# A change to a kernel

A Trainium2 kernel in raw Bass. Each change is traced through the code before it is run; then its result is given, and at the end why.

## The inputs

From the reference program:

~~~python
D_MODEL = 1024
BATCH = 1
SEQ = 2048
DEPTH = 1
DEC_BATCH = 1
DEC_SEQ = 64
PAST_LEN = 4096
CHUNK = 64
MIX_WIDTH = D_MODEL
A_WIDTH = MIX_WIDTH // 2
A_HEAD_DIM = 64
A_HEADS = A_WIDTH // A_HEAD_DIM
A_KV_HEADS = A_HEADS // 4
A_GROUP = A_HEADS // A_KV_HEADS
A_KV_WIDTH = A_KV_HEADS * A_HEAD_DIM
WINDOW = 128
WIN_CHUNKS = WINDOW // CHUNK
ROT_DIM = A_HEAD_DIM // 4
ROPE_THETA = 500000.0
M_WIDTH = MIX_WIDTH - A_WIDTH
M_HEADS = 4
M_HEAD_DIM = M_WIDTH // M_HEADS
CONV_WIDTH = 4
N_GROUPS = 4
EXPERTS_PER_GROUP = 8
N_EXPERTS = N_GROUPS * EXPERTS_PER_GROUP
TOP_K_INNER = 2
D_EXPERT = D_MODEL // 2
MOE_BLOCK = 128
EPS = 1e-6
SPLIT_SIZES = (A_WIDTH, A_KV_WIDTH, A_KV_WIDTH, 2 * M_WIDTH, M_WIDTH, M_HEADS, M_HEADS, M_WIDTH)
SPLIT_OFFSETS = tuple(int(o) for o in np.cumsum(SPLIT_SIZES)[:-1])
D_IN = sum(SPLIT_SIZES)
kernel_name = 'stream_hybrid_swa_sink_mlstm_hmoe_step'
~~~

The reference program's inputs, by name, type and shape:

~~~text
x_prompt: float32 [1, 2048, 1024]
x_sample: float32 [1, 64, 1024]
c_prompt: float32 [1, 1024]
c_sample: float32 [1, 1024]
cache_win_k: float32 [1, 1, 128, 2, 64]
cache_win_v: float32 [1, 1, 128, 2, 64]
state_conv: float32 [1, 1, 3, 1024]
state_C: float32 [1, 1, 4, 128, 128]
state_n: float32 [1, 1, 4, 128]
state_m: float32 [1, 1, 4]
w_ada: float32 [1, 1024, 6144]
b_ada: float32 [1, 6144]
g_norm_mix: float32 [1, 1024]
g_norm_ffn: float32 [1, 1024]
w_in: float32 [1, 1024, 2824]
attn_sinks: float32 [1, 8]
conv_w: float32 [1, 4, 1024]
conv_b: float32 [1, 1024]
b_igate: float32 [1, 4]
b_fgate: float32 [1, 4]
g_mhnorm: float32 [1, 512]
w_out: float32 [1, 1024, 1024]
w_router_group: float32 [1, 1024, 4]
b_router_group: float32 [1, 4]
w_router_expert: float32 [1, 1024, 32]
b_router_expert: float32 [1, 32]
w_exp_gate: float32 [1, 32, 1024, 512]
w_exp_up: float32 [1, 32, 1024, 512]
w_exp_down: float32 [1, 32, 512, 1024]
g_final: float32 [1024]
~~~

## The kernel

This version passes the check below. Parts that the changes do not touch are left out, as marked.

~~~python
from contextlib import ExitStack
import concourse.bass as bass
from concourse import mybir
F32 = mybir.dt.float32
I32 = mybir.dt.int32
U32 = mybir.dt.uint32
ALU = mybir.AluOpType
ACT = mybir.ActivationFunctionType
AX = mybir.AxisListType
P = 128
D = 1024
KT = D // P
SEQ, DEC, PAST = 2048, 64, 4096
NPT = SEQ // P
NT = NPT + 1
SAMPLE = NT - 1
# ... lines 17 to 21 left out
MH, MD = 4, 128
CW = 4
NG, EPG = 4, 8
NE = NG * EPG
# ... lines 26 to 28 left out
NB = NE * CAP
SLOTS = NB * P
TRASH = 2 * NT * P
EPS = 1e-6
# ... lines 33 to 39 stand in the diff
    def __call__(self, ins):
        self.n += 1
        ins.then_inc(self.s, 1)
        self.eng.wait_ge(self.s, self.base + self.n)
def has(t):
    return not isinstance(t, int) or 0 <= t < NT
# ... lines 46 to 63 left out
def past(v):
    return not isinstance(v, int) or v > 0
def upto(v):
    return min(v, NT) if isinstance(v, int) else v
def build(nc, a, o):
    with ExitStack() as ctx:
        def sb(name, shape, dt=F32):
            return ctx.enter_context(nc.sbuf_tensor(name, shape, dt))
        def dram(name, shape):
            return nc.dram_tensor(name, shape, F32, kind="Internal").ap()
        S, spare = {}, {}
        def sem(name):
            if name not in S:
                S[name] = ctx.enter_context(nc.semaphore(name))
            return S[name]
# ... lines 79 to 101 left out
        iotas = sb("iotas", [P, NG + 2 * NE])
# ... lines 103 to 119 left out
        xr = sb("xr", [P, D])
# ... lines 121 to 124 left out
        og = sb("og", [P, MH, MD])
# ... lines 126 to 130 left out
        smf = sm[:, :, :].rearrange("p a b -> p (a b)")
        yf = y[:, :, :].rearrange("p a b -> p (a b)")
# ... lines 133 to 135 left out
        kTs = sb("kTs", [P, P])
# ... lines 137 to 142 stand in the diff
        C_s = sb("C_sa", [P, MH, MD + 1])
        mix = sb("mix", [P, D])
        mT = sb("mT", [P, KT, P])
        num = sb("num", [P, MH, MD + 1])
# ... lines 147 to 157 left out
        nr = sb("nr", [P, 8])
# ... lines 159 to 180 left out
        xg, xT, aT, eT, yrow = xr, hT, qT, wT, mix
        f_r = [[big[:, (4 * i + j) * D:(4 * i + j + 1) * D] for j in range(4)] for i in range(2)]
        f_g = [sb("f_g0", [P, 2]), sb("f_g1", [P, 2])]
        b0 = ctx.enter_context(nc.psum_tensor("b0", [P, 512], F32))
        b1 = ctx.enter_context(nc.psum_tensor("b1", [P, 512], F32))
        b2 = ctx.enter_context(nc.psum_tensor("b2", [P, 512], F32))
        b34 = ctx.enter_context(nc.psum_tensor("b34", [P, 1024], F32))
        b56 = ctx.enter_context(nc.psum_tensor("b56", [P, 1024], F32))
        b7 = ctx.enter_context(nc.psum_tensor("b7", [P, 512], F32))
# ... lines 190 to 203 left out
        def _(sp):
# ... lines 205 to 262 left out
            def load_x(t, p):
                if isinstance(t, int) and t == 0:
                    return
                if past(t):
                    sp.wait_ge(sem("g_n1"), t)
# ... lines 268 to 270 left out
            def load_rope(t, p):
                if past(t):
                    sp.wait_ge(sem("rope_ok"), t)
                move("rope_in", rope_t[:], a["rope"][rows(t), :])
# ... lines 275 to 290 left out
            def states(t, p):
                if isinstance(t, int) and t in (NPT - 1, SAMPLE):
                    s_ = "p" if t < NPT else "s"
                    sp.wait_ge(sem("state_ok"), 1 + (t == SAMPLE))
# ... lines 295 to 297 left out
            def stores(t, p):
                sp.wait_ge(sem("h2"), t + 1)
                move("st_done", x1_d[rows(t), :], xr[:])
                move("st_done", h2_d[rows(t), :], mix[:])
                if isinstance(t, int) and t == NPT - 1:
                    modrow(row_gate, 1, 2)
# ... lines 304 to 314 stand in the diff
                if has(t - 1):
# ... lines 316 to 318 left out
            def weights(e, k):
                for j, name in enumerate(("w_g", "w_u", "w_d")):
                    src = a[name][e] if isinstance(e, int) else a[name][bass.ds(e, 1), :, :]
                    pat = "(p k) n -> p (k n)" if isinstance(e, int) else "a (p k) n -> p (a k n)"
                    move(f"we_in{k}", we[k][j], src.rearrange(pat, p=P))
            sp.wait_ge(sem("g_o"), NT)
# ... lines 325 to 374 left out
            sp.wait_ge(sem("y_out0"), 16 * (NPT // 2 + 1))
            sp.wait_ge(sem("y_out1"), 16 * (NPT // 2))
# ... lines 377 to 381 left out
        def _(pool):
            st = Steps(pool, sem("pool_step"))
            def rotate(t, p):
                pool.wait_ge(sem("rope_in"), 16 * (t + 1))
                pool.wait_ge(sem("c_q"), t + 1)
# ... lines 387 to 394 left out
                pool.tensor_tensor(qk[:, :, 0:ROT], rt[:, 0, :, :], rt[:, 1, :, :], ALU.add).then_inc(sem("rope_ok"), 1)
                if past(t):
                    pool.wait_ge(sem("g_pv1"), t)
                apart(pool)
                pool.tensor_copy(vk[p][:], qkv[:, 10:12, :]).then_inc(sem("vk_ok"), 1)
            def scatter(t, p):
# ... lines 401 to 406 left out
                st(pool.tensor_scalar(tok_s[:, 1:2], tok_s[:, 0:1], float(NT * P), 0.0, ALU.add, ALU.add))
# ... lines 408 to 410 left out
                                            tok_s[:, k:k + 1], None).then_inc(sem("scat"), 16)
# ... lines 412 to 419 stand in the diff
            pool.wait_ge(sem("idx_ok"), 1)
            pool.wait_ge(sem("cnt_ok"), 1)
            pool.wait_ge(sem("st_done"), 32 * NT)
            with pool.Fori(0, NE) as e:
# ... lines 424 to 444 left out
        def _(act):
            st = Steps(act, sem("act_step"))
            A = nc.scalar.activation
            copy = ACT.Copy
            act.preload_act_table_set("natural_log_exp_and_others")
            act.wait_ge(sem("c_in"), 16)
# ... lines 451 to 461 stand in the diff
            def evac_q(t, p):
                act.wait_ge(sem("g_q"), t + 1)
                if past(t):
                    act.wait_ge(sem("g_tk"), t)
                if past(t):
                    act.wait_ge(sem("vk_ok"), t)
                if isinstance(t, int) and t == SAMPLE:
                    act.wait_ge(sem("kv_out"), 32)
                A(qkv[:, 0:8, :].rearrange("p a b -> p (a b)"), b2[:], copy).then_inc(sem("c_q"), 1)
            def evac_kv(t, p):
                act.wait_ge(sem("g_kv"), t + 1)
                A(qkv[:, 8:12, :].rearrange("p a b -> p (a b)"), b0[:, 0:256], copy).then_inc(sem("c_kv"), 1)
            def evac_c(i, bank):
                def f(t, p):
                    act.wait_ge(sem(f"g_qk{i}"), t + 1)
                    if past(t):
                        act.wait_ge(sem("conv_ok"), t)
                    A(cT[:, 4 * i:4 * i + 4, CW - 1:], bank[:].rearrange("p (a b) -> p a b", a=4), copy)\
                        .then_inc(sem(f"c_qk{i}"), 1)
                return f
            def evac_vm(t, p):
                act.wait_ge(sem("g_vm"), t + 1)
                if past(t):
                    act.wait_ge(sem("g_delta"), t)
                A(vmo[:, :, 0:MD], b1[:].rearrange("p (a b) -> p a b", a=MH), copy).then_inc(sem("c_vm"), 1)
            def evac_o(t, p):
# ... lines 488 to 498 stand in the diff
                A(gr[:, 2, :], gr[:, 2, :], ACT.Ln, bias=one_c[0:MH, 0:1]).then_inc(sem("f_log"), 1)
                m_in = m_sa if isinstance(t, int) and t == SAMPLE else m_st[1 - p]
                act.wait_ge(sem("gate_m"), t + 1)
                A(stk[32:32 + MH, :], stk[0:MH, :], ACT.Exp, bias=g1c[:, 0:1])
                A(stk[64:64 + MH, :], gr[:, 4, :], ACT.Exp, bias=m_in[:, 0:1], scale=-1.0)
                A(stk[96:96 + MH, :], gr[:, 5, :], ACT.Exp, scale=-1.0)
                A(g1c[:, 1:2], gr[:, 4, P - 1:P], ACT.Exp, bias=m_in[:, 0:1], scale=-1.0).then_inc(sem("gate_e"), 1)
            def kr(t, p):
                act.wait_ge(sem("g_kr"), t + 1)
                act.wait_ge(sem("c_cols"), t + 1)
                if isinstance(t, int) and t == SAMPLE:
                    act.wait_ge(sem("state_out"), 48)
                for h in range(MH):
                    last = A(kw[:, h, :], b56[:, h * MD:(h + 1) * MD], copy, scale=cols[:, 32 + h:33 + h])
                last.then_inc(sem("c_kw"), 1)
            def probs(j):
                def f(t, p):
                    act.wait_ge(sem(f"smax{j}"), t + 1)
                    for g in range(G):
                        A(sm[:, g, :], sm[:, g, :], ACT.Exp, bias=at4[:, 1, g:g + 1], scale=HD ** -0.5,
                          accum_out=at4[:, 2, g:g + 1])
                    A(at4[:, 3, :], at4[:, 3, :], ACT.Exp).then_inc(sem(f"probs{j}"), 1)
                return f
            def w_exp(t, p):
                act.wait_ge(sem("w_arg"), t + 1)
                for h in range(MH):
                    last = A(wT[:, h, :], wT[:, h, :], ACT.Exp, bias=cols[:, h:h + 1])
                last.then_inc(sem("w_exp"), 1)
            def probs_t(j):
                def f(t, p):
                    act.wait_ge(sem(f"g_pt{j}"), t + 1)
                    A(pT[:, 1, :, :], b34[:, 512:1024].rearrange("p (a b) -> p a b", a=4), copy).then_inc(sem(f"c_pta{j}"), 1)
                return f
            def inter(t, p):
                act.wait_ge(sem("g_inter"), t + 1)
# ... lines 534 to 537 left out
            def mid(t, p):
                act.wait_ge(sem("c_num"), t + 1)
# ... lines 540 to 544 left out
                st(A(ml4[:, 4, :], ml4[:, 3, :], ACT.Ln, bias=eps_c[:, 0:1], scale=1.0 / MD))
                A(ml4[:, 5, :], ml4[:, 4, :], ACT.Exp, scale=-0.5).then_inc(sem("h_rs"), 1)
            def mixT(t, p):
                act.wait_ge(sem("g_mx0"), t + 1)
                A(mT[:, 0:4, :], b2[:].rearrange("p (a b) -> p a b", a=4), copy).then_inc(sem("c_mx0"), 1)
                act.wait_ge(sem("g_mx1"), t + 1)
# ... lines 551 to 563 stand in the diff
                A(rc[:, 10:11], rc[:, 9:10], ACT.Exp).then_inc(sem("e_exp"), 1)
# ... lines 565 to 605 stand in the diff
                g0 = act.value_load(cnt_i[0:1, 1, bass.ds(e, 1)], min_val=0, max_val=NB)
# ... lines 607 to 617 stand in the diff
                st(A(nr[0:n, 1:2], nr[0:n, 0:1], ACT.Ln, bias=eps_c[0:n, 0:1], scale=1.0 / D))
                A(nr[0:n, 2:3], nr[0:n, 1:2], ACT.Exp, scale=-0.5).then_inc(sem("f_rs"), 1)
            start = st.n
            with act.Fori(0, NPT // 2) as i:
# ... lines 622 to 627 left out
        def _(pe):
# ... lines 629 to 643 left out
            def norm(t, p):
# ... lines 645 to 650 stand in the diff
                    last = tr(b0[:, k * P:(k + 1) * P], smf[:, k:D:KT])
# ... lines 652 to 674 stand in the diff
                            last = mm(bank[:, c * P:(c + 1) * P], w_in[:, k, at:at + P], hT[:, k, :],
                                      start=k == 0, stop=k == KT - 1)
                    last.then_inc(sem(f"g_qk{i}"), 1)
                return f
# ... lines 679 to 684 left out
            def qk(t, p):
# ... lines 686 to 688 left out
                if past(t):
                    pe.wait_ge(sem("c_pta1"), t)
                if isinstance(t, int) and t == 0:
                    pe.wait_ge(sem("c_state"), 1)
                for g in range(G):
                    tr(b34[:, g * P:(g + 1) * P], qkv[:, 2 * g:2 * g + 2, :].rearrange("p a b -> p (a b)"))
# ... lines 695 to 710 stand in the diff
                    last = tr(b56[:, h * P:(h + 1) * P], y[:, MH + h, :])
                last.then_inc(sem("g_kr"), 1)
                for h in range(MH):
                    last = mm(b56[:, 512 + h * P:512 + (h + 1) * P], y[:, MH + h, :], y[:, h, :], start=True, stop=True)
                last.then_inc(sem("g_sc"), 1)
            def scores(j):
                def f(t, p):
                    if j == 0:
                        pe.wait_ge(sem("c_cols"), t + 1)
                    else:
                        pe.wait_ge(sem("c_inter"), t + 1)
                    kp = prev(t, p, kT, kTs)
                    r = slice(HD * j, HD * j + HD)
                    for g in range(G):
                        mm(b34[:, g * 256:g * 256 + P], qT[r, g, :], kp[r, :], start=True, stop=True)
                        last = mm(b34[:, g * 256 + P:g * 256 + 256], qT[r, g, :], kT[p][r, :], start=True, stop=True)
                    last.then_inc(sem(f"g_s{j}"), 1)
                return f
            def intra(t, p):
                pe.wait_ge(sem("c_T"), t + 1)
                pe.wait_ge(sem("c_kw"), t + 1)
# ... lines 732 to 744 stand in the diff
                    vp = prev(t, p, vk, vs)
                    for g in range(G):
                        at = j * 256 + g * HD
                        mm(b7[:, at:at + HD], pT[:, 0, g, :], vp[:, j, :], start=True, stop=False)
                        last = mm(b7[:, at:at + HD], pT[:, 1, g, :], vk[p][:, j, :], start=False, stop=True)
                    last.then_inc(sem(f"g_pv{j}"), 1)
# ... lines 751 to 759 stand in the diff
                last.then_inc(sem("g_delta"), 1)
                if isinstance(t, int) and t in (NPT - 1, SAMPLE):
                    pe.wait_ge(sem("c_delta"), t + 1)
                    for h in range(MH):
                        last = tr(b56[:, h * P:(h + 1) * P], C[:, h, 0:MD])
                    last.then_inc(sem("g_stout"), 1)
# ... lines 766 to 783 stand in the diff
                        last = mm(bank[:], mT[:, k, :], w_out[:, k, i * 512:(i + 1) * 512], start=k == 0, stop=k == KT - 1)
                    last.then_inc(sem(f"g_pr{i}"), 1)
            def route(t, p):
                pe.wait_ge(sem("h2"), t + 1)
                for i, bank in ((0, b0), (1, b1)):
                    for k in range(4):
                        last = tr(bank[:, k * P:(k + 1) * P], mix[:, 4 * i + k:D:KT])
                    last.then_inc(sem(f"g_hT{i}"), 1)
                pe.wait_ge(sem("c_hT1"), t + 1)
# ... lines 793 to 798 stand in the diff
            pe.wait_ge(sem("win_in"), 16 * KT)
            pe.wait_ge(sem("wout_in"), 16)
# ... lines 801 to 840 stand in the diff
            pe.wait_ge(sem("c_rank"), NT)
            mm(b2[:, 0:NE], ones[:], Msum[:], start=True, stop=True).then_inc(sem("g_cnt"), 1)
# ... lines 843 to 851 left out
            def expert(e, k, i):
# ... lines 853 to 860 left out
                with pe.Fori(0, n) as b:
# ... lines 862 to 868 left out
                    for j in range(FT):
                        if j >= 2:
                            pe.wait_ge(sem("a_ok"), FT * g + j - 1)
                        for q, wt in ((0, w_g), (1, w_u)):
                            bank, at = (b2, b7)[j % 2], q * P
# ... lines 874 to 887 left out
        def _(dve):
# ... lines 889 to 923 left out
            def norm(t, p):
                s_ = 1 if isinstance(t, int) and t == SAMPLE else 0
                dve.wait_ge(sem("modc_in"), 16 * 4)
                if past(t):
                    dve.wait_ge(sem("g_o"), t)
# ... lines 929 to 935 left out
            def gates_evac(t, p):
                dve.wait_ge(sem("g_gates"), t + 1)
                v.tensor_scalar(gr[:, 0, :], b0[0:MH, 0:P], b_i[:, 0:1], None, ALU.add)
                v.tensor_scalar(gr[:, 1, :], b0[0:MH, P:2 * P], b_f[:, 0:1], None, ALU.add).then_inc(sem("c_gates"), 1)
            def qk(t, p):
                dve.wait_ge(sem("g_tk"), t + 1)
                v.tensor_copy(qT[:], b34[:, 0:512].rearrange("p (a b) -> p a b", a=G))
                v.tensor_copy(kT[p][:], b34[:, 512:640]).then_inc(sem("c_tk"), 1)
            def prep(t, p):
# ... lines 945 to 952 stand in the diff
                st(last)
                for j in range(CW - 1):
                    for c in range(KT):
                        last = v.scalar_tensor_tensor(out=y[:, c, :], in0=cT[:, c, j:j + P], scalar=taps[:, j, c:c + 1],
                                                      in1=y[:, c, :], op0=ALU.mult, op1=ALU.add)
# ... lines 958 to 961 left out
                if isinstance(t, int) and t >= NPT - 1:
                    at = P if t < NPT else DEC
                    st(v.tensor_copy(hist[t == SAMPLE][:].rearrange("p j c -> p c j"), cT[:, :, at:at + CW - 1]))
# ... lines 965 to 975 stand in the diff
                dve.wait_ge(sem("c_gates"), t + 1)
                if past(t):
# ... lines 978 to 991 left out
                st(v.tensor_tensor(gr[:, 5, :], gr[:, 3, :], gr[:, 4, :], ALU.add))
                v.tensor_copy(m_st[p][:], gr[:, 5, P - 1:P])
                v.tensor_scalar(g1c[:, 0:1], gr[:, 4, P - 1:P], -1.0, None, ALU.mult).then_inc(sem("gate_m"), 1)
                if past(t):
                    dve.wait_ge(sem("mixed_h"), t)
                v.tensor_tensor(md, gr[:, 4, :].rearrange("p (a b) -> p a b", a=1).broadcast_to([MH, MH, P]),
# ... lines 998 to 1003 stand in the diff
            def softmax(j):
# ... lines 1005 to 1012 stand in the diff
                    st(v.scalar_tensor_tensor(out=at4[:, 0, :], in0=at4[:, 0, :], scalar=HD ** -0.5,
                                              in1=sinks[:, 4 * j:4 * j + 4], op0=ALU.mult, op1=ALU.max))
                    v.tensor_scalar(at4[:, 1, :], at4[:, 0, :], -1.0, None, ALU.mult)
                    v.tensor_tensor(at4[:, 3, :], sinks[:, 4 * j:4 * j + 4], at4[:, 0, :], ALU.subtract).then_inc(sem(f"smax{j}"), 1)
                return f
            def weights(t, p):
# ... lines 1019 to 1031 stand in the diff
                    dve.wait_ge(sem(f"g_pv{j}"), t + 1)
                    if j == 0:
                        if past(32 * t):
                            dve.wait_ge(sem("st_done"), 32 * t)
                        if past(t):
# ... lines 1037 to 1041 left out
            def inter(t, p):
                C = C_s if isinstance(t, int) and t == SAMPLE else C_p
                dve.wait_ge(sem("g_intra"), t + 1)
                dve.wait_ge(sem("c_inter"), t + 1)
                for i in range(2):
# ... lines 1047 to 1052 stand in the diff
                                                  op0=ALU.mult, op1=ALU.add)
                last.then_inc(sem("c_delta"), 1)
                if isinstance(t, int) and t in (NPT - 1, SAMPLE):
                    dve.wait_ge(sem("g_stout"), 1 + (t == SAMPLE))
                    if t == SAMPLE:
                        dve.wait_ge(sem("state_out"), 48)
                    v.tensor_copy(kw[:], b56[:, 0:512].rearrange("p (a b) -> p a b", a=MH)).then_inc(sem("state_ok"), 1)
            def mid(t, p):
                dve.wait_ge(sem("c_num"), t + 1)
                st(v.scalar_tensor_tensor(out=ml4[:, 0, :], in0=num[:, :, MD], scalar=-1.0, in1=num[:, :, MD],
                                          op0=ALU.mult, op1=ALU.max))
                st(v.tensor_tensor(ml4[:, 0, :], ml4[:, 0, :], cols[:, 96:96 + MH], ALU.max))
                st(v.reciprocal(ml4[:, 0, :], ml4[:, 0, :]))
# ... lines 1066 to 1074 stand in the diff
                st(v.tensor_tensor(wT[:], num[:, :, 0:MD], bc(ml4[:, 6, :], [P, MH, MD]), ALU.mult))
# ... lines 1076 to 1081 stand in the diff
                dve.wait_ge(sem("xr_in"), 16 * (t + 1))
                dve.wait_ge(sem("g_mx1"), t + 1)
                for i, bank in ((0, b1), (1, b2)):
                    h = slice(512 * i, 512 * i + 512)
                    dve.wait_ge(sem(f"g_pr{i}"), t + 1)
                    v.tensor_tensor(mix[:, h], bank[:], row_gate[:, h], ALU.mult).then_inc(sem(f"c_pr{i}"), 1)
                    dve.wait_ge(sem(f"c_pr{i}"), t + 1)
                    last = v.tensor_tensor(xr[:, h], xr[:, h], mix[:, h], ALU.add)
                last.then_inc(sem("x1_ok"), 1)
                dve.wait_ge(sem("rstd2"), t + 1)
                st(v.scalar_tensor_tensor(out=mix[:], in0=xr[:], scalar=nr[:, 6:7], in1=row_g2[:], op0=ALU.mult, op1=ALU.mult))
# ... lines 1093 to 1099 stand in the diff
                apart(dve)
# ... lines 1101 to 1104 left out
                st(v.tensor_scalar(gmk[:, 0, :], io4, rc[:, 2:3], None, ALU.is_equal))
# ... lines 1106 to 1114 left out
                v.tensor_scalar(oh[:, 0, :], io32, rc[:, 2:3], None, ALU.is_equal)
                st(v.tensor_scalar(oh[:, 1, :], io32, rc[:, 3:4], None, ALU.is_equal))
                m = v.tensor_tensor(oh[:, 2, :], oh[:, 0, :], oh[:, 1, :], ALU.add)
                if sample:
# ... lines 1119 to 1124 stand in the diff
                st(v.tensor_tensor(rc[:, 11:12], rc[:, 11:12], rc[:, 1:2], ALU.mult))
                st(v.reciprocal(rc[:, 12:13], rc[:, 11:12]))
# ... lines 1127 to 1129 left out
                v.tensor_tensor(Msum[:], Msum[:], oh[:, 2, :], ALU.add).then_inc(sem("Msum_ok"), 1)
                v.tensor_tensor(oh[:, 3, :], b2[:, 64:64 + NE], slot0, ALU.add).then_inc(sem("c_rank"), 1)
                dve.wait_ge(sem("c_rank"), t + 1)
# ... lines 1133 to 1135 left out
                if sample:
                    st(v.scalar_tensor_tensor(out=rc[:, 13:15], in0=rc[:, 13:15], scalar=padcol[:, 0:1], in1=padcol[:, 1:3],
                                              op0=ALU.mult, op1=ALU.add))
                if past(32 * t):
                    dve.wait_ge(sem("scat"), 32 * t)
                v.tensor_copy(dst[:], rc[:, 13:15]).then_inc(sem("dst_ok"), 1)
# ... lines 1142 to 1164 stand in the diff
            st(v.tensor_scalar(cnt_f[:, 0, :], b2[0:1, 0:NE], P - 1.0, None, ALU.add))
# ... lines 1166 to 1169 left out
            st(v.tensor_tensor_scan(cnt_f[:, 1, :], ones[0:1, 0:NE], cnt_f[:, 0, :], 0.0, ALU.mult, ALU.add))
# ... lines 1171 to 1179 left out
            dve.wait_ge(sem("rstd2"), NT)
            v.tensor_tensor(idx_all, smf[:, 0:NB], num_f, ALU.add).then_inc(sem("idx_ok"), 1)
# ... lines 1182 to 1184 left out
            with dve.Fori(0, NE) as e:
                n = dve.value_load(cnt_i[0:1, 0, bass.ds(e, 1)], min_val=1, max_val=CAP)
                g0 = dve.value_load(cnt_i[0:1, 1, bass.ds(e, 1)], min_val=0, max_val=NB)
                with dve.Fori(0, n) as b:
                    g = g0 + b
                    for i, bank in ((0, b0), (1, b1)):
                        dve.wait_ge(sem(f"g_x{i}"), g + 1 + i)
                        last = v.tensor_copy(xT[:, 4 * i:4 * i + 4, :], bank[:].rearrange("p (a b) -> p a b", a=4))
                    last.then_inc(sem("c_x"), 1)
                    for j in range(FT):
# ... lines 1195 to 1206 stand in the diff
                r0, r1, x1, out = (z[0:n, :] for z in f_r[k])
                gate5 = row_s2 if isinstance(t, int) and t == SAMPLE else row_gate
# ... lines 1209 to 1214 left out
                v.tensor_tensor(x1, x1, r0, ALU.add).then_inc(sem("f_x"), 1)
# ... lines 1216 to 1290 left out
~~~

## The check

Each version is built for the chip and then run in the instruction-level simulator with its race detector on. The run must end, and the outputs must be finite and agree with the reference within bounds. A version can fail by a data race, a semaphore race, a deadlock, NaN or inf, wrong values, a read of memory that it has not written, or a refusal by the build. The simulator fills memory that was never written with NaN and refuses most reads of bytes that still belong to an earlier tile.

## Change 1, to the kernel above

~~~diff
--- before.py
+++ after.py
@@ -33,7 +33,7 @@
 BIG = 1e30
 Q0, K0, C0, VM0, I0, F0, O0, DIN = 0, 512, 768, 1792, 2304, 2308, 2312, 2824
 NADA = 6 * D // 512
-STEPS = {"dve": 96, "act": 14, "pool": 6}
+STEPS = {"dve": 88, "act": 18, "pool": 6}
 class Steps:
     def __init__(self, eng, s):
         self.eng, self.s, self.base, self.n = eng, s, 0, 0
@@ -137,6 +137,7 @@
         vk = [sb("vk0", [P, NKV, HD]), sb("vk1", [P, NKV, HD])]
         vs = sb("vs", [P, NKV, HD])
         pT = sb("pT", [P, 2, 4, P])
+        pTf = pT[:, :, :, :].rearrange("p a b c -> p (a b c)")
         wT = sb("wT", [P, MH, P])
         kw = sb("kw", [P, MH, MD])
         C_p = sb("C_pr", [P, MH, MD + 1])
@@ -304,11 +305,12 @@
                     modrow(row_s2, 1, 3)
                     modrow(row_g2, 1, 4)
             def turn(t, p):
-                if has(t):
-                    load_rope(t, p)
                 if has(t - 1):
                     load_xr(t - 1, 1 - p)
                     windows(t - 1, 1 - p)
+                if has(t):
+                    load_rope(t, p)
+                if has(t - 1):
                     states(t - 1, 1 - p)
                 if has(t + 1):
                     load_x(t + 1, 1 - p)
@@ -412,8 +414,9 @@
             pool.wait_ge(sem("list_init"), 16 * 5)
             pool.wait_ge(sem("const_in"), 16 * 21)
             def turn(t, p):
-                if has(t - 1):
-                    rotate(t - 1, 1 - p)
+                if has(t):
+                    rotate(t, p)
+                if has(t - 1):
                     scatter(t - 1, 1 - p)
             walk(pool, turn, st, STEPS["pool"])
             st(pool.tensor_copy(sidx[:], sidx_f[:]))
@@ -451,11 +454,11 @@
             A(cs[:], cc[:], ACT.Exp, scale=-1.0).then_inc(sem("c_exp"), 1)
             def norm(t, p):
                 act.wait_ge(sem("x_in"), 16 * (t + 1))
-                if past(upto(t - 1)):
-                    act.wait_ge(sem("g_inter"), upto(t - 1))
                 if past(t - 1):
-                    act.wait_ge(sem("c_num"), t - 1)
-                st(A(yf, smf, ACT.Square, accum_out=nr[:, 0:1]))
+                    act.wait_ge(sem("c_delta"), t - 1)
+                if isinstance(t, int) and t - 2 == NPT - 1:
+                    act.wait_ge(sem("state_ok"), 1)
+                st(A(b56[:], smf, ACT.Square, accum_out=nr[:, 0:1]))
                 st(A(nr[:, 1:2], nr[:, 0:1], ACT.Ln, bias=eps_c[:, 0:1], scale=1.0 / D))
                 st(A(nr[:, 2:3], nr[:, 1:2], ACT.Exp, scale=-0.5))
                 A(smf, smf, copy, scale=nr[:, 2:3]).then_inc(sem("xn_ok"), 1)
@@ -488,11 +491,19 @@
                 act.wait_ge(sem("g_o"), t + 1)
                 if past(t):
                     act.wait_ge(sem("mixed_h"), t)
-                A(og[:].rearrange("p a b -> p (a b)"), b2[:], ACT.Exp, scale=-1.0).then_inc(sem("c_o"), 1)
+                A(og[:].rearrange("p a b -> p (a b)"), b7[:], ACT.Exp, scale=-1.0).then_inc(sem("c_o"), 1)
+            def sig_o(t, p):
+                act.wait_ge(sem("o_1e"), t + 1)
+                st(A(og[:], og[:], ACT.Ln))
+                A(og[:], og[:], ACT.Exp, scale=-1.0).then_inc(sem("o_sig"), 1)
             def prep(t, p):
                 act.wait_ge(sem("conv_y"), t + 1)
-                act.wait_ge(sem("g_n1"), upto(t + 2))
-                A(smf, yf, ACT.Exp, scale=-1.0).then_inc(sem("silu_e"), 1)
+                if past(t):
+                    act.wait_ge(sem("g_pv1"), t)
+                A(pTf, yf, ACT.Exp, scale=-1.0).then_inc(sem("silu_e"), 1)
+                act.wait_ge(sem("silu_1e"), t + 1)
+                st(A(pTf, pTf, ACT.Ln))
+                A(pTf, pTf, ACT.Exp, scale=-1.0).then_inc(sem("silu_s"), 1)
             def gate(t, p):
                 act.wait_ge(sem("f_neg"), t + 1)
                 st(A(gr[:, 2, :], gr[:, 2, :], ACT.Exp))
@@ -551,13 +562,17 @@
                 A(mT[:, 4:8, :], b0[:].rearrange("p (a b) -> p a b", a=4), copy).then_inc(sem("c_mx1"), 1)
             def proj(t, p):
                 act.wait_ge(sem("x1_ok"), t + 1)
-                st(A(yf, xr[:], ACT.Square, accum_out=nr[:, 4:5]))
+                act.wait_ge(sem("c_delta"), t + 1)
+                if isinstance(t, int) and t in (NPT - 1, SAMPLE):
+                    act.wait_ge(sem("state_ok"), 1 + (t == SAMPLE))
+                st(A(b56[:], xr[:], ACT.Square, accum_out=nr[:, 4:5]))
                 st(A(nr[:, 5:6], nr[:, 4:5], ACT.Ln, bias=eps_c[:, 0:1], scale=1.0 / D))
                 A(nr[:, 6:7], nr[:, 5:6], ACT.Exp, scale=-0.5).then_inc(sem("rstd2"), 1)
-            def route(t, p):
+            def route_hT(t, p):
                 for i, bank in ((0, b0), (1, b1)):
                     act.wait_ge(sem(f"g_hT{i}"), t + 1)
                     A(mT[:, 4 * i:4 * i + 4, :], bank[:].rearrange("p (a b) -> p a b", a=4), copy).then_inc(sem(f"c_hT{i}"), 1)
+            def route(t, p):
                 act.wait_ge(sem("g_max"), t + 1)
                 A(rc[:, 4:8], lg8[:, 0:NG], ACT.Exp, bias=rc[:, 0:1], accum_out=rc[:, 1:2]).then_inc(sem("g_exp"), 1)
                 act.wait_ge(sem("e_dif"), t + 1)
@@ -565,41 +580,45 @@
             act.wait_ge(sem("const_in"), 16 * 21)
             act.wait_ge(sem("init_ok"), 1)
             def turn(t, p):
+                if has(t - 1):
+                    kr(t - 1, 1 - p)
+                    w_exp(t - 1, 1 - p)
+                    probs(0)(t - 1, 1 - p)
                 if has(t):
                     evac_q(t, p)
                 if has(t - 1):
-                    prep(t - 1, 1 - p)
-                    gate(t - 1, 1 - p)
+                    probs_t(0)(t - 1, 1 - p)
                 if has(t):
                     evac_kv(t, p)
                 if has(t - 1):
-                    kr(t - 1, 1 - p)
-                if has(t):
-                    evac_c(0, b1)(t, p)
-                if has(t - 1):
-                    probs(0)(t - 1, 1 - p)
-                if has(t):
-                    evac_c(1, b2)(t, p)
-                if has(t - 1):
-                    w_exp(t - 1, 1 - p)
-                    probs_t(0)(t - 1, 1 - p)
                     inter(t - 1, 1 - p)
                     probs(1)(t - 1, 1 - p)
                     mid(t - 1, 1 - p)
                 if has(t):
+                    evac_c(0, b1)(t, p)
+                if has(t - 1):
+                    probs_t(1)(t - 1, 1 - p)
+                if has(t):
+                    evac_c(1, b2)(t, p)
                     evac_vm(t, p)
                 if has(t - 1):
-                    probs_t(1)(t - 1, 1 - p)
-                if has(t):
-                    evac_o(t, p)
+                    mixT(t - 1, 1 - p)
                 if has(t + 1):
                     norm(t + 1, 1 - p)
-                if has(t - 1):
-                    mixT(t - 1, 1 - p)
+                if has(t):
+                    prep(t, p)
+                if has(t - 1):
                     proj(t - 1, 1 - p)
+                if has(t):
+                    gate(t, p)
+                    evac_o(t, p)
+                    sig_o(t, p)
+                if has(t - 1):
+                    route_hT(t - 1, 1 - p)
                     route(t - 1, 1 - p)
             norm(0, 0)
             walk(act, turn, st, STEPS["act"])
+            act.preload_act_table_set("silu_and_others")
             act.wait_ge(sem("cnt_ok"), 1)
             with act.Fori(0, NE) as e:
                 n = act.value_load(cnt_i[0:1, 0, bass.ds(e, 1)], min_val=1, max_val=CAP)
@@ -607,11 +626,11 @@
                 with act.Fori(0, n) as b:
                     for j in range(FT):
                         act.wait_ge(sem("gu"), FT * (g0 + b) + j + 1)
-                        A(eT[:, j, :], (b2, b7)[j % 2][:, 0:P], ACT.Exp, scale=-1.0)\
-                            .then_inc(sem("ge"), 1)
+                        A(eT[:, j, :], (b2, b7)[j % 2][:, 0:P], ACT.Silu).then_inc(sem("ge"), 1)
                     act.wait_ge(sem("dn"), g0 + b + 1)
                     act.wait_ge(sem("row_st"), 16 * (g0 + b + 1))
                     A(yrow[:], b56[:], copy).then_inc(sem("ye"), 1)
+            act.preload_act_table_set("natural_log_exp_and_others")
             def last_norm(t, k, n=P):
                 act.wait_ge(sem("f_x"), t + 1)
                 st(A(f_r[k][3][0:n, :], f_r[k][2][0:n, :], ACT.Square, accum_out=nr[0:n, 0:1]))
@@ -645,6 +664,8 @@
                 pe.wait_ge(sem("xn_ok"), t + 1)
                 if past(t):
                     pe.wait_ge(sem("c_gates"), t)
+                if past(t - 1):
+                    pe.wait_ge(sem("c_hT0"), t - 1)
                 if isinstance(t, int) and t == 0:
                     pe.wait_ge(sem("ada_row"), NADA)
                 for k in range(4):
@@ -652,23 +673,23 @@
                 last.then_inc(sem("g_n0"), 1)
                 if past(t):
                     pe.wait_ge(sem("c_vm"), t)
+                if past(t - 1):
+                    pe.wait_ge(sem("c_hT1"), t - 1)
                 for k in range(4):
                     last = tr(b1[:, k * P:(k + 1) * P], smf[:, 4 + k:D:KT])
                 last.then_inc(sem("g_n1"), 1)
-            def rowgroup(name, bank, c0, n, free, extra=0):
+            def rowgroup(name, bank, c0, n, free, back):
                 def f(t, p):
                     pe.wait_ge(sem("c_n1"), t + 1)
-                    if past(t - 1) or not extra:
-                        pe.wait_ge(sem(free), t - 1 if extra else t + 1)
+                    if past(t + 1 - back):
+                        pe.wait_ge(sem(free), t + 1 - back)
                     for k in range(KT):
                         last = mm(bank[:, 0:n], hT[:, k, :], w_in[:, k, c0:c0 + n], start=k == 0, stop=k == KT - 1)
                     last.then_inc(sem(name), 1)
                 return f
-            def colgroup(i, bank, free, extra):
+            def colgroup(i, bank, free):
                 def f(t, p):
-                    pe.wait_ge(sem("c_n1"), t + 1)
-                    if past(t - 1) or not extra:
-                        pe.wait_ge(sem(free), t - 1 if extra else t + 1)
+                    pe.wait_ge(sem(free), t + 1)
                     for c in range(4):
                         for k in range(KT):
                             at = C0 + (4 * i + c) * P
@@ -695,16 +716,17 @@
                 tr(b34[:, 512:640], qkv[:, 8:10, :].rearrange("p a b -> p (a b)")).then_inc(sem("g_tk"), 1)
             def gate(t, p):
                 pe.wait_ge(sem("diag_ok"), t + 1)
-                if past(t):
-                    pe.wait_ge(sem("att1"), t)
+                pe.wait_ge(sem("c_o"), t + 1)
                 mm(b7[:], negones[:], md, start=True, stop=True).then_inc(sem("g_negm"), 1)
                 pe.wait_ge(sem("stk_ok"), t + 1)
+                pe.wait_ge(sem("c_tk"), t + 1)
                 tr(b34[:, 640:768], stk[:])
                 mm(b34[:, 768:768 + MH], ones[0:MH, :], dd[:], start=True, stop=True).then_inc(sem("g_cols"), 1)
             def kr(t, p):
                 pe.wait_ge(sem("silu_y"), t + 1)
-                if past(t):
-                    pe.wait_ge(sem("c_delta"), t)
+                pe.wait_ge(sem("xn_ok"), upto(t + 2))
+                if past(t):
+                    pe.wait_ge(sem("rstd2"), t)
                 if isinstance(t, int) and t == SAMPLE:
                     pe.wait_ge(sem("state_ok"), 1)
                 for h in range(MH):
@@ -732,13 +754,16 @@
                 for h in range(MH):
                     last = mm(head2(b56, h), wT[:, h, :], vmo[:, h, :], start=True, stop=True)
                 last.then_inc(sem("g_intra"), 1)
-            def pv(j):
+            def turned(j):
                 def f(t, p):
                     pe.wait_ge(sem(f"probs{j}"), t + 1)
                     for half in range(2):
                         for g in range(G):
                             last = tr(b34[:, half * 512 + g * P:half * 512 + (g + 1) * P], sm[:, g, half * P:(half + 1) * P])
                     last.then_inc(sem(f"g_pt{j}"), 1)
+                return f
+            def pv(j):
+                def f(t, p):
                     pe.wait_ge(sem(f"c_ptd{j}"), t + 1)
                     pe.wait_ge(sem(f"c_pta{j}"), t + 1)
                     pe.wait_ge(sem("vk_ok"), t + 1)
@@ -751,9 +776,15 @@
                 return f
             def inter(t, p):
                 C = C_s if isinstance(t, int) and t == SAMPLE else C_p
+                if past(t):
+                    pe.wait_ge(sem("c_delta"), t)
+                pe.wait_ge(sem("c_ptd0"), t + 1)
+                pe.wait_ge(sem("c_pta0"), t + 1)
                 for h in range(MH):
                     last = mm(head2(b34, h), y[:, h, :], C[:, h, :], start=True, stop=True)
                 last.then_inc(sem("g_inter"), 1)
+            def delta(t, p):
+                C = C_s if isinstance(t, int) and t == SAMPLE else C_p
                 pe.wait_ge(sem("c_num"), t + 1)
                 for h in range(MH):
                     last = mm(head2(b56, h), kw[:, h, :], vmo[:, h, :], start=True, stop=True)
@@ -766,18 +797,16 @@
             def mixT(t, p):
                 pe.wait_ge(sem("mixed_h"), t + 1)
                 pe.wait_ge(sem("att1"), t + 1)
-                pe.wait_ge(sem("c_o"), upto(t + 2))
+                pe.wait_ge(sem("c_qk1"), upto(t + 2))
                 for k in range(4):
                     last = tr(b2[:, k * P:(k + 1) * P], mix[:, k:D:KT])
                 last.then_inc(sem("g_mx0"), 1)
-                pe.wait_ge(sem("c_n0"), upto(t + 3))
                 pe.wait_ge(sem("c_gates"), upto(t + 2))
                 for k in range(4):
                     last = tr(b0[:, k * P:(k + 1) * P], mix[:, 4 + k:D:KT])
                 last.then_inc(sem("g_mx1"), 1)
             def proj(t, p):
                 pe.wait_ge(sem("c_mx1"), t + 1)
-                pe.wait_ge(sem("c_n1"), upto(t + 3))
                 pe.wait_ge(sem("c_vm"), upto(t + 2))
                 for i, bank in ((0, b1), (1, b2)):
                     for k in range(KT):
@@ -793,6 +822,7 @@
                 for k in range(KT):
                     last = mm(b2[:, 0:NG + NE], mT[:, k, :], w_r[:, k, :], start=k == 0, stop=k == KT - 1)
                 last.then_inc(sem("g_lg"), 1)
+            def rank(t, p):
                 pe.wait_ge(sem("M_ok"), t + 1)
                 mm(b2[:, 64:64 + NE], lower[:], oh[:, 2, :], start=True, stop=False)
                 mm(b2[:, 64:64 + NE], ones[:], Msum[:], start=False, stop=True).then_inc(sem("g_rank"), 1)
@@ -801,40 +831,45 @@
             def turn(t, p):
                 if has(t - 1):
                     qk(t - 1, 1 - p)
-                if has(t):
-                    rowgroup("g_q", b2, Q0, 512, "c_rank", 1)(t, p)
-                if has(t - 1):
                     gate(t - 1, 1 - p)
-                if has(t):
-                    rowgroup("g_kv", b0, K0, 256, "c_hT0", 1)(t, p)
-                if has(t - 1):
                     kr(t - 1, 1 - p)
-                if has(t):
-                    colgroup(0, b1, "c_hT1", 1)(t, p)
-                if has(t - 1):
                     scores(0)(t - 1, 1 - p)
                 if has(t):
-                    colgroup(1, b2, "c_q", 0)(t, p)
+                    rowgroup("g_q", b2, Q0, 512, "c_rank", 2)(t, p)
                 if has(t - 1):
                     intra(t - 1, 1 - p)
+                    turned(0)(t - 1, 1 - p)
+                if has(t):
+                    rowgroup("g_kv", b0, K0, 256, "c_n0", 0)(t, p)
+                if has(t - 1):
                     pv(0)(t - 1, 1 - p)
                     inter(t - 1, 1 - p)
                 if has(t):
                     gates(t, p)
                 if has(t - 1):
                     scores(1)(t - 1, 1 - p)
-                if has(t):
-                    rowgroup("g_vm", b1, VM0, 512, "c_qk0")(t, p)
+                    delta(t - 1, 1 - p)
+                if has(t):
+                    colgroup(0, b1, "c_n1")(t, p)
+                if has(t - 1):
+                    turned(1)(t - 1, 1 - p)
+                if has(t):
+                    colgroup(1, b2, "c_q")(t, p)
                 if has(t - 1):
                     pv(1)(t - 1, 1 - p)
                 if has(t):
-                    rowgroup("g_o", b2, O0, 512, "c_qk1")(t, p)
+                    rowgroup("g_vm", b1, VM0, 512, "c_qk0", 0)(t, p)
+                if has(t - 1):
+                    mixT(t - 1, 1 - p)
+                    proj(t - 1, 1 - p)
+                if has(t):
+                    rowgroup("g_o", b7, O0, 512, "att1", 1)(t, p)
+                if has(t - 1):
+                    route(t - 1, 1 - p)
                 if has(t + 1):
                     norm(t + 1, 1 - p)
                 if has(t - 1):
-                    mixT(t - 1, 1 - p)
-                    proj(t - 1, 1 - p)
-                    route(t - 1, 1 - p)
+                    rank(t - 1, 1 - p)
             norm(0, 0)
             walk(pe, turn)
             pe.wait_ge(sem("Msum_ok"), NT)
@@ -945,8 +980,7 @@
                 dve.wait_ge(sem("c_qk0"), t + 1)
                 dve.wait_ge(sem("c_qk1"), t + 1)
                 if past(t):
-                    dve.wait_ge(sem("rstd2"), t)
-                dve.wait_ge(sem("xn_ok"), upto(t + 2))
+                    dve.wait_ge(sem("g_inter"), t)
                 for c in range(KT):
                     last = v.tensor_scalar(y[:, c, :], cT[:, c, CW - 1:CW - 1 + P], taps[:, CW - 1, c:c + 1],
                                            taps[:, CW, c:c + 1], ALU.mult, ALU.add)
@@ -965,11 +999,12 @@
                 new = hist_in[:].rearrange("p j c -> p c j") if isinstance(t, int) and t == NPT - 1 else cT[:, :, P:P + CW - 1]
                 v.tensor_copy(cT[:, :, 0:CW - 1], new).then_inc(sem("conv_ok"), 1)
                 dve.wait_ge(sem("silu_e"), t + 1)
-                st(v.tensor_scalar(smf, smf, 1.0, None, ALU.add))
-                st(v.reciprocal(smf, smf))
-                v.scalar_tensor_tensor(out=yf[:, 0:512], in0=yf[:, 0:512], scalar=MD ** -0.5, in1=smf[:, 0:512],
+                v.tensor_scalar(pTf, pTf, 1e18, 1.0, ALU.min, ALU.add).then_inc(sem("silu_1e"), 1)
+            def silu(t, p):
+                dve.wait_ge(sem("silu_s"), t + 1)
+                v.scalar_tensor_tensor(out=yf[:, 0:512], in0=yf[:, 0:512], scalar=MD ** -0.5, in1=pTf[:, 0:512],
                                        op0=ALU.mult, op1=ALU.mult)
-                v.tensor_tensor(yf[:, 512:1024], yf[:, 512:1024], smf[:, 512:1024], ALU.mult).then_inc(sem("silu_y"), 1)
+                v.tensor_tensor(yf[:, 512:1024], yf[:, 512:1024], pTf[:, 512:1024], ALU.mult).then_inc(sem("silu_y"), 1)
             def gate(t, p):
                 sample = isinstance(t, int) and t == SAMPLE
                 m_in = m_sa if sample else m_st[1 - p]
@@ -998,6 +1033,7 @@
                                 bc(ident[0:MH, 0:MH], [MH, MH, P]), ALU.mult).then_inc(sem("diag_ok"), 1)
                 dve.wait_ge(sem("gate_e"), t + 1)
                 v.tensor_scalar(dd[:], ident[0:MH, 0:MH], g1c[:, 1:2], None, ALU.mult).then_inc(sem("stk_ok"), 1)
+            def columns(t, p):
                 dve.wait_ge(sem("g_cols"), t + 1)
                 v.tensor_copy(cols[:], b34[:, 640:768])
                 v.tensor_copy(dec[:], b34[:, 768:768 + MH]).then_inc(sem("c_cols"), 1)
@@ -1005,8 +1041,7 @@
                 def f(t, p):
                     m = (0 if t == 0 else 2 if t == SAMPLE else 1) if isinstance(t, int) else 1
                     dve.wait_ge(sem(f"g_s{j}"), t + 1)
-                    if j == 1:
-                        dve.wait_ge(sem("g_pt0"), t + 1)
+                    dve.wait_ge(sem("g_pt0" if j else "g_n1"), t + 1 if j else upto(t + 2))
                     st(v.tensor_tensor(sm[:], b34[:].rearrange("p (a b) -> p a b", a=4),
                                        amask[:, m:m + 1, :].broadcast_to([P, 4, 2 * P]), ALU.add))
                     st(v.tensor_reduce(at4[:, 0, :], sm[:], AX.X, ALU.max))
@@ -1019,13 +1054,17 @@
                 dve.wait_ge(sem("g_negm"), t + 1)
                 v.tensor_tensor(wT[:], b7[:].rearrange("p (a b) -> p a b", a=MH),
                                 cmask[:].rearrange("p (a b) -> p a b", a=1).broadcast_to([P, MH, P]), ALU.add).then_inc(sem("w_arg"), 1)
+            def weights2(t, p):
                 dve.wait_ge(sem("w_exp"), t + 1)
                 dve.wait_ge(sem("g_sc"), t + 1)
                 v.tensor_tensor(wT[:], b56[:, 512:1024].rearrange("p (a b) -> p a b", a=MH), wT[:], ALU.mult).then_inc(sem("c_T"), 1)
-            def attend(j):
+            def turned(j):
                 def f(t, p):
                     dve.wait_ge(sem(f"g_pt{j}"), t + 1)
                     v.tensor_copy(pT[:, 0, :, :], b34[:, 0:512].rearrange("p (a b) -> p a b", a=4)).then_inc(sem(f"c_ptd{j}"), 1)
+                return f
+            def attend(j):
+                def f(t, p):
                     dve.wait_ge(sem(f"probs{j}"), t + 1)
                     st(v.tensor_tensor(at4[:, 4, :], at4[:, 2, :], at4[:, 3, :], ALU.add))
                     st(v.reciprocal(at4[:, 4, :], at4[:, 4, :]))
@@ -1047,6 +1086,8 @@
                     part = num[:, 2 * i:2 * i + 2, :]
                     last = v.tensor_tensor(part, b56[:, 512 * i:512 * i + 2 * (MD + 1)].rearrange("p (a b) -> p a b", a=2), part, ALU.add)
                 last.then_inc(sem("c_num"), 1)
+            def delta(t, p):
+                C = C_s if isinstance(t, int) and t == SAMPLE else C_p
                 dve.wait_ge(sem("g_delta"), t + 1)
                 for h in range(MH):
                     last = v.scalar_tensor_tensor(out=C[:, h, :], in0=C[:, h, :], scalar=dec[:, h:h + 1], in1=head2(b56, h),
@@ -1066,9 +1107,7 @@
                 st(v.tensor_tensor(ml4[:, 1, :], ml4[:, 0, :], ml4[:, 0, :], ALU.mult))
                 dve.wait_ge(sem("h_sq"), t + 1)
                 v.tensor_tensor(ml4[:, 3, :], ml4[:, 1, :], ml4[:, 2, :], ALU.mult).then_inc(sem("h_ms"), 1)
-                dve.wait_ge(sem("c_o"), t + 1)
-                st(v.tensor_scalar(og[:], og[:], 1.0, None, ALU.add))
-                st(v.reciprocal(og[:], og[:]))
+                dve.wait_ge(sem("o_sig"), t + 1)
                 v.tensor_tensor(og[:], og[:], g_mh[:], ALU.mult)
                 dve.wait_ge(sem("h_rs"), t + 1)
                 st(v.tensor_tensor(ml4[:, 6, :], ml4[:, 5, :], ml4[:, 0, :], ALU.mult))
@@ -1076,6 +1115,9 @@
                 if past(32 * t):
                     dve.wait_ge(sem("st_done"), 32 * t)
                 v.tensor_tensor(mix[:, 512:1024].rearrange("p (a b) -> p a b", a=MH), wT[:], og[:], ALU.mult).then_inc(sem("mixed_h"), 1)
+            def out_gate(t, p):
+                dve.wait_ge(sem("c_o"), t + 1)
+                v.tensor_scalar(og[:], og[:], 1e18, 1.0, ALU.min, ALU.add).then_inc(sem("o_1e"), 1)
             def proj(t, p):
                 sample = isinstance(t, int) and t == SAMPLE
                 dve.wait_ge(sem("rows_in"), 16 * (6 if sample else 3))
@@ -1093,7 +1135,7 @@
                 v.tensor_tensor(mix[:], mix[:], row_s2[:], ALU.add).then_inc(sem("h2"), 1)
             def route(t, p):
                 sample = isinstance(t, int) and t == SAMPLE
-                io4, io32, slot0 = iotas[:, 0:NG], iotas[:, NG:NG + NE], iotas[:, NG + NE:]
+                io4, io32 = iotas[:, 0:NG], iotas[:, NG:NG + NE]
                 dve.wait_ge(sem("g_lg"), t + 1)
                 v.tensor_tensor(lg8[:, 0:NG], b2[:, 0:NG], b_r[:, 0:NG], ALU.add)
                 st(v.tensor_tensor(le[:], b2[:, NG:NG + NE], b_r[:, NG:NG + NE], ALU.add))
@@ -1119,6 +1161,9 @@
                     st(m)
                     m = v.tensor_scalar(oh[:, 2, :], oh[:, 2, :], padcol[:, 0:1], None, ALU.mult)
                 m.then_inc(sem("M_ok"), 1)
+            def rank(t, p):
+                sample = isinstance(t, int) and t == SAMPLE
+                slot0 = iotas[:, NG + NE:]
                 dve.wait_ge(sem("g_exp"), t + 1)
                 dve.wait_ge(sem("e_exp"), t + 1)
                 st(v.tensor_scalar(rc[:, 11:12], rc[:, 10:11], 1.0, None, ALU.add))
@@ -1142,23 +1187,35 @@
             def turn(t, p):
                 if has(t - 1):
                     qk(t - 1, 1 - p)
-                    prep(t - 1, 1 - p)
-                    gate(t - 1, 1 - p)
+                    columns(t - 1, 1 - p)
+                    weights(t - 1, 1 - p)
                     softmax(0)(t - 1, 1 - p)
-                    weights(t - 1, 1 - p)
+                    weights2(t - 1, 1 - p)
+                    turned(0)(t - 1, 1 - p)
                     attend(0)(t - 1, 1 - p)
                     inter(t - 1, 1 - p)
                 if has(t):
                     gates_evac(t, p)
                 if has(t - 1):
                     softmax(1)(t - 1, 1 - p)
+                    delta(t - 1, 1 - p)
                     mid(t - 1, 1 - p)
+                    turned(1)(t - 1, 1 - p)
                     attend(1)(t - 1, 1 - p)
+                if has(t):
+                    prep(t, p)
+                if has(t - 1):
+                    proj(t - 1, 1 - p)
+                if has(t):
+                    gate(t, p)
+                    silu(t, p)
+                    out_gate(t, p)
+                if has(t - 1):
+                    route(t - 1, 1 - p)
                 if has(t + 1):
                     norm(t + 1, 1 - p)
                 if has(t - 1):
-                    proj(t - 1, 1 - p)
-                    route(t - 1, 1 - p)
+                    rank(t - 1, 1 - p)
             norm(0, 0)
             walk(dve, turn, st, STEPS["dve"])
             dve.wait_ge(sem("g_cnt"), 1)
@@ -1195,12 +1252,6 @@
                         bank = (b2, b7)[j % 2]
                         q = FT * g + j
                         dve.wait_ge(sem("ge"), q + 1)
-                        v.tensor_scalar(eT[:, j, :], eT[:, j, :], 1.0, None, ALU.add).then_inc(sem("s_one"), 1)
-                        dve.wait_ge(sem("s_one"), q + 1)
-                        v.reciprocal(eT[:, j, :], eT[:, j, :]).then_inc(sem("s_rec"), 1)
-                        dve.wait_ge(sem("s_rec"), q + 1)
-                        v.tensor_tensor(eT[:, j, :], bank[:, 0:P], eT[:, j, :], ALU.mult).then_inc(sem("s_silu"), 1)
-                        dve.wait_ge(sem("s_silu"), q + 1)
                         v.tensor_tensor(aT[:, j, :], bank[:, P:2 * P], eT[:, j, :], ALU.mult).then_inc(sem("a_ok"), 1)
             dve.wait_ge(sem("rows4_in"), 48)
             def last_rows(t, k, half, n=P):
~~~

### Trace

1. Hunks, in order.
- STEPS: dve 96→88, act 14→18.
- `pTf`, a flat view of `pT`.
- SP `turn`: `load_xr` and `windows` now precede `load_rope`.
- Pool: `rotate(t, p)` runs one turn earlier.
- ACT: the `norm` and `proj` Square outputs go to `b56`. `evac_o` reads `b7`. `sig_o` is new. `prep` works in `pTf`. `route_hT` is split off and the turn reordered. The expert loop uses Silu, with two table preloads.
- PE: `norm` gains `c_hT0`/`c_hT1`. `rowgroup` takes `back`. Waits change in `gate`, `kr`, `inter` and `mixT`. `turned`, `delta` and `rank` are split off, `g_o` moves to `b7`, and the turn is reordered.
- DVE: `prep`, `silu`, `columns`, `weights2`, `turned`, `delta`, `out_gate` and `rank` are separated. Two reciprocal chains become clamp-and-add with Ln/Exp on ACT. The expert silu chain is removed.

2. Step counts. ACT per turn before: norm 3, gate 1, mid 1, proj 2 = 7. Two turns per loop body give 14, matching the old constant. The new `st(...)` in `sig_o` and in `prep` make 9, so 18. DVE loses two in prep and two in mid per turn: 96-8=88. Pool keeps 3 per turn, 6. All agree.

3. Bank b2 in turn T, with s=T-1. `g_q(T)` waits `c_rank` ≥ T-1, which is rank(T-2), done in turn T-1. ACT copies (`c_q`), `colgroup(1)` waits `c_q` T+1, and mixT(s) waits `c_qk1` upto(s+2)=T+1. `g_pr1` follows `c_mx1`, which ACT issues after the b2 copy. The logits follow `h2`, and rank follows `M_ok`, issued after DVE read the logits. Each hand-over carries a wait.

4. Banks b0 and b1. b0: `g_kv` waits `c_n0` T+1; mixT waits `c_gates` T+1; norm(T+1) waits `c_hT0` ≥ T, supplied by `route_hT(s)`. b1: `colgroup(0)` waits `c_n1`, `g_vm` waits `c_qk0`, proj waits `c_vm`, the route transposes come after `h2`, and norm waits `c_hT1` ≥ T. At T=0, norm(1) skips the hT waits and needs only `c_gates` 1 and `c_vm` 1. The removed `c_n0`/`c_n1` waits in mixT and proj belonged to a norm(T+1) issued earlier on PE. It now comes after them, and PE matmuls complete in program order.

5. Bank b7. `g_o(T)` waits `att1` ≥ T: attend(1)(s) has read the bank. The next `g_negm` waits `c_o` t+1, so ACT's read is over. DVE reads `b7` in weights. pv(0) waits `c_ptd0`, which DVE issues after that read. pv(1) waits `c_ptd1`, after attend(0). No pair is left open.

6. Bank pair b34. The PE gate writes 640:768 beside DVE's read of 512:640. `c_tk` t+1 now separates these. scores(0) waits `c_cols`, turned(0) waits `probs0`, inter waits `c_ptd0` and `c_pta0`, scores(1) waits `c_inter`, and turned(1) waits `probs1`. The next qk waits `c_pta1`, and PE had already passed `c_ptd1` inside pv(1).

7. b56 as a discard area for Square. The Trainium skill's PSUM page allows fp32 ScalarE writes and warns that any two engines in one bank and quadrant collide. norm(T+1) waits `c_delta` ≥ T, so delta(s) has been read. Could PE's next kr(T) overlap it? It waits `xn_ok` ≥ T+2 and `rstd2` ≥ T, so both Square passes are over. At s=15 PE also writes the state transposes; norm(17) does not exist, and proj(15) waits `state_ok` 1; proj(16) waits 2. norm(0) takes no wait against the start-up code, whose bank use is left out. norm(1) in turn 0 precedes any b56 user in the turns.

8. `pTf`. ACT prep(T) waits `g_pv1` ≥ T, so pv(1)(s) has finished reading pT. DVE clamps after `silu_e`, ACT takes Ln/Exp after `silu_1e`, and DVE multiplies after `silu_s`. The next pT writes, in turned(0) and probs_t(0), come after `g_pt0`, which needs `smax0` from later DVE work. Closed on both sides.

9. `y`. prep(T) overwrites it after `g_inter` ≥ T. PE's earlier readers, kr and the score products, precede inter in order. The old `rstd2` and `xn_ok` waits guarded yf as Square scratch, a use that is gone. PE kr(T) waits `silu_y`.

10. `sm`. softmax(0)(s) waits `g_n1` ≥ T+1, the norm(T) transposes in turn T-1. The wait protecting turned(1)'s read from `load_x` is in lines left out; `load_x` itself is unchanged. ACT prep no longer touches sm.

11. `og`, `vmo`, `hT`. evac_o(T) waits `mixed_h` ≥ T, out_gate waits `c_o`, sig_o waits `o_1e`, and mid waits `o_sig`. vmo is overwritten after `g_delta` ≥ T. intra(T) reads it next turn, after PE passed `c_vm` T+1 in proj(s) or norm(T+1). DVE norm(T+1) waits `g_o` ≥ T+1, and `g_o` is PE's last reader of hT.

12. Gate data. gate(T) now runs a turn before its PE reader. The place of `md` is left out; the old order already wrote it after `mixed_h` and before weights. `cols` and `dec` are written in columns(s), after mid(s-1) and delta(s-1). `stk` is rewritten by ACT after its own `c_cols` wait in kr(s). Parity: gate(T,p) matches the former gate(s,1-p).

13. Deadlock, middle turn. DVE prep(T) stops for `silu_e`. ACT must first pass evac_vm (`g_vm`), mixT (`g_mx0`, `g_mx1`) and norm(T+1) (`x_in`, `c_delta`). PE mixT needs `mixed_h` and `att1`, both from DVE before prep. SP's `load_x` needs no later DVE work in the printed lines. DVE proj needs `g_pr`, which PE issues after `c_mx1`. `rstd2` comes after ACT prep, which needs only `silu_1e`, already given. ACT gate needs `f_neg` after proj. evac_o needs `g_o`, before PE route. `route_hT` follows sig_o, whose `o_1e` DVE gives before route. DVE norm needs `g_n1`, before PE rank. There is no cycle.

14. Ends. Turn 0: no s part; ACT norm(1) needs `x_in` 32, whose load needs `g_n1` 1 from norm(0). Turn 16: evac_q(16) waits `kv_out` 32 from windows(15), now ahead of `load_rope`, which needs `rope_ok` 16 from Pool turn 15. Turn 17: upto clamps `xn_ok`, `c_qk1`, `c_gates` and `c_vm` to 17, all reached.

15. Pool. rotate(T) waits `g_pv1` ≥ T, which PE gives without needing rotate(T). evac_q(T) waits `vk_ok` ≥ T, from the previous Pool turn. scatter(s) waits for rank(s), and DVE rank's `scat` ≥ 32s is from Pool turn T-1.

16. Numbers. exp(-ln(1+min(e,1e18))) equals the sigmoid, and the clamp takes inf to 1e18, so Ln gets a finite input. In the expert loop Silu replaces x·sigmoid(x). DVE still waits `ge` before reading the bank's other half, and only Copy shares that loop; the ScalarE page lists copy in every set and Silu among the functions. The set name `silu_and_others` is not confirmed there. The natural-log set is reloaded before `last_norm`.

17. Weighing. The riskiest access is ACT's Square into `b56`; `xn_ok` upto(t+2), `rstd2` and `c_delta` close it within the turns. What remains is start-up bank use for norm(0) and support for the Silu set. The printed lines show no fault, so a pass is expected.

Verdict before the run: it passes the check (chance of passing: 82 in 100).

### Result

The version passed the check.

## Why change 1 passed

A near version failed with a data race:

~~~text
PsumBankConflict: PSUM bank conflict (core 0): DVE READ(b34) and the earlier PE WRITE(b34) both use PSUM bank 4, partitions 0-31, and nothing orders them: the earlier instruction is PE instruction #236 and engine DVE is only synchronized with PE instructions through #234.
Prior Instruction I-2037 :  PE Matmult wait:S[stk_ok]>=1 out=[dt.float32@b34_set+640:[[1024, 128], [1, 128]]] in=[dt.float32@ident_set:[[128, 128], [1, 128]], dt.float32@stk_set:[[128, 128], [1, 128]]] start_tensor_calc=True stop_tensor_calc=True is_transpose=True tile_size=(128, 128) tile_position=(0, 0) 
[cut]
~~~

From that version to this one:

~~~diff
--- before.py
+++ after.py
@@ -720,4 +720,5 @@
                 mm(b7[:], negones[:], md, start=True, stop=True).then_inc(sem("g_negm"), 1)
                 pe.wait_ge(sem("stk_ok"), t + 1)
+                pe.wait_ge(sem("c_tk"), t + 1)
                 tr(b34[:, 640:768], stk[:])
                 mm(b34[:, 768:768 + MH], ones[0:MH, :], dd[:], start=True, stop=True).then_inc(sem("g_cols"), 1)
~~~

The most exposed place is the second half of `b34`. DVE `qk` copies columns 512:640 (`kT`), and PE `gate` then writes 640:768 into the same 2 KiB bank.

In the earlier passing kernel, DVE ran `qk`, `prep` and `gate` of one tile in that order. PE's wait for `stk_ok` therefore also covered the `kT` copy. This change moves DVE `gate` of a tile one turn earlier, ahead of the same tile's `qk` in the next turn, so `stk_ok` can be met before that copy starts.

The line `pe.wait_ge(sem("c_tk"), t + 1)` restores the order, because `c_tk` is raised by the `kT` copy itself. DVE does not depend on PE's gate output before that copy, so the wait closes no cycle.

The near version lacks only this line. Its message names a PE transpose into `b34` at +640, with `wait:S[stk_ok]>=1`, so it is the first tile. It also names an unordered DVE read in bank 4. That read is the `kT` copy: the `qT` copy reads only the first bank, and DVE's later reads of `b34` come after its wait for `g_cols`. The columns are disjoint, yet they conflict. The PSUM page and the message both go by bank and partitions, not by address.

The Square passes into `b56` are held by `c_delta`, and by `state_ok` at the state tiles. PE `kr` waits for `xn_ok` and `rstd2`.

The trace in hindsight. Step 6 decided it: it names the write to 640:768 beside the read of 512:640 and the `c_tk` wait between them. That is the near version's fault. Step 17 ranked `b56` as riskier, and its waits do close within the turns.

Recounted: ACT 9 steps per turn, 18 per body; DVE four fewer per turn, 96 to 88; `norm(T+1)` waits `c_delta` T; `kr(T)` waits `xn_ok` T+2 and `rstd2` T; Pool `scat` 32s. 

Steps 7 (start-up use of `b56`), 10 (`sm` against the load) and 12 (place of `md`) rested partly on left-out lines, and step 16 left the name `silu_and_others` open. The pass settles these doubts for the simulator; a chip run is not run.

To carry over. When a producer's work is moved ahead of another instruction on its engine, list what its semaphore covered only through queue order. Check each PSUM reader by bank, not by column, for a wait that covers it.
